# A change to a kernel

A Trainium2 kernel in raw Bass. Each change is traced through the code before it is run; then its result is given, and at the end why.

## The inputs

From the reference program:

~~~python
D_MODEL = 2048
BATCH = 1
SEQ = 256
DEPTH = 1
MEM_LEN = 256
A_HEADS = 6
A_HEAD_DIM = 128
A_KV_RANK = 256
IDX_HEADS = 16
IDX_DIM = 64
TOPK_MAX = 256
Q_BLOCK = 128
B_HEADS = 12
B_KV_HEADS = 2
B_HEAD_DIM = 64
WINDOW = 128
BAND_BLOCK = 128
C_HEADS = 4
C_HEAD_DIM = 128
NUM_BUCKETS = 32
MAX_DISTANCE = 128
EPS = 1e-6
A_WIDTH = A_HEADS * A_HEAD_DIM
B_WIDTH = B_HEADS * B_HEAD_DIM
B_KV_WIDTH = B_KV_HEADS * B_HEAD_DIM
C_WIDTH = C_HEADS * C_HEAD_DIM
N_BRANCH = 3
IN_SIZES = (A_WIDTH, A_KV_RANK, IDX_HEADS * IDX_DIM, IDX_DIM, IDX_HEADS, A_WIDTH,
            B_WIDTH, B_KV_WIDTH, B_KV_WIDTH, B_WIDTH,
            C_WIDTH, C_WIDTH,
            N_BRANCH * D_MODEL)
IN_COLS = sum(IN_SIZES)
N_META = 16
POOL_WIDTH = D_MODEL // 2
POOL_WINDOWS = (2, 4, 8, 16)
N_POOL_GROUPS = len(POOL_WINDOWS)
POOL_GROUP_DIM = POOL_WIDTH // N_POOL_GROUPS
CONV_WIDTH = D_MODEL // 2
CONV_KERNEL = 31
D_FF = 4 * D_MODEL
IN_COLS_2 = POOL_WIDTH + 2 * CONV_WIDTH + 2 * D_MODEL
def setup_inputs(seed=0):
    out = dict(first_inputs(seed))
    for name, value in second_inputs(seed + 1).items():
        if name != "x":
            out[name + "_2"] = value
    return out
def setup_inputs(seed=0):
    import zlib
    import numpy as np
    out = dict(_drawn_inputs(seed))
    spreads = {}
    factors = {'norm_g': 2.907,
     'kv_norm_g': 8.0,
     'idx_k_ln_g': 4.277,
     'idx_k_ln_b': 7.786,
     'q_norm_a': 8.0,
     'k_norm_a': 8.0,
     'q_norm_b': 8.0,
     'k_norm_b': 8.0,
     'sinks_b': 200.0,
     'mem_norm_g': 8.0,
     'q_norm_c': 8.0,
     'k_norm_c': 8.0,
     'gate_bias': 8.0,
     'b_dw_2': 200.0,
     'conv_ln_b_2': 200.0,
     'meta_2': 6.211,
     'g_pre_mix_2': 8.0,
     'pool_scale_2': 8.0,
     'conv_ln_g_2': 64.0,
     'g_post_mix_2': 8.0,
     'g_pre_mlp_2': 8.0,
     'g_post_mlp_2': 8.0}
    for name, (base, spread) in spreads.items():
        noise = np.random.default_rng([zlib.crc32(name.encode()), seed]).standard_normal(out[name].shape)
        drawn = base * np.exp(spread * noise) if base else spread * noise
        out[name] = __import__('jax').numpy.asarray(drawn.astype(out[name].dtype))
    for name, factor in factors.items():
        out[name] = (out[name] * factor).astype(out[name].dtype)
    return out
~~~

## The kernel

This version passes the check below. Parts that the changes do not touch are left out, as marked.

~~~python
import math
from contextlib import ExitStack
import numpy as np
import concourse.bass as bass
from concourse import mybir
F32 = mybir.dt.float32
F32R = mybir.dt.float32r
ALU = mybir.AluOpType
ACT = mybir.ActivationFunctionType
AX = mybir.AxisListType.X
P = 128
D = 2048
KT = D // P
T = 256
META = 16
TM = T + META
A_HEADS, B_HEADS, C_HEADS = 6, 12, 4
IDX_HEADS, IDX_DIM, B_DIM = 16, 64, 64
# ... lines 19 to 24 left out
TAPS = 31
# ... lines 26 to 30 left out
ROW = 512
SLAB = 4
STAGES = 8
COPIES = 16
PAIRS = 4
# ... lines 36 to 38 left out
E_AQ, E_CKV, E_IQ = 0, 6, 8
L_AGATE, L_BQ, L_BGATE, L_CQ, L_CGATE = 0, 6, 12, 18, 22
# ... lines 41 to 63 left out
class Chain:
    def __init__(self, eng, sem):
        self.eng, self.sem, self.n, self.term = eng, sem, 0, 0
    def __call__(self, ins):
        ins.then_inc(self.sem, 1)
        self.n += 1
        self.eng.wait_ge(self.sem, self.n + self.term)
    def put(self, ins):
        ins.then_inc(self.sem, 1)
        self.n += 1
def repeat(eng, count, unroll, body, chain=None, links=0):
    whole = count // unroll
    start = 0
    if whole >= 2:
        n0 = chain.n if chain else 0
        with eng.Fori(0, whole) as i:
            if chain:
                chain.term = i * links
            for u in range(unroll):
                body(i, u)
        if chain:
            assert chain.n - n0 == links, (chain.n - n0, links)
            chain.n, chain.term = n0 + whole * links, 0
# ... lines 87 to 102 stand in the diff
        self.slab0, self.group0 = slab0, group0
        return slab0 + self.steps * self.S, group0 + self.steps * len(self.parts)
    def slab(self, i, u, idx):
        n = self.slab0 + u * self.S + idx
        return n + i * (self.unroll * self.S), n
    def group(self, i, u, part):
        g = self.group0 + u * len(self.parts) + part
        last = self.slab0 + u * self.S + self.ends[part]
        return g + i * (self.unroll * len(self.parts)), g % 2, last + i * (self.unroll * self.S)
def build(nc, A, out):
    ctx = ExitStack()
    with ctx:
        ctx.enter_context(nc.sbuf_tensor("arena", [P, 53200], F32))
        BASE = 16512
        def at(name, kb, shape, dt=F32):
            return nc.alloc_sbuf_tensor_at(name, shape, dt, offset=BASE + int(kb * KB))
        def sem(name):
            return ctx.enter_context(nc.semaphore(name))
# ... lines 121 to 123 left out
        stage_rows = at("stage_rows", 0, [P, STAGES, 2, ROW])
        high_rows = at("high_rows", 32, [P, PAIRS, 2, ROW], F32R)
        low_rows = at("low_rows", 48, [P, PAIRS, 2, ROW], F32R)
# ... lines 127 to 136 left out
        Z = 85
# ... lines 138 to 194 left out
        m_pair = at("m_pair", Z + 64, [P, KT, 2, T], F32R)
        mixed = at("mixed", Z + 16, [P, 2, D])
        mix_gain = at("mix_gain", Z + 32, [P, D])
        gain_rows = at("gain_rows", Z + 40, [P, D])
        first_high = at("first_high", Z + 98, [P, 3, 2, ROW], F32R)
        first_low = at("first_low", Z + 110, [P, 3, 2, ROW], F32R)
# ... lines 201 to 206 stand in the diff
        bias_dram = nc.dram_tensor("bias_rows", [NB, COPIES, 3 * P], F32, kind="Internal")
        iw = small[:, 0:32].rearrange("p (t h) -> p t h", t=2)
        negmax = small[:, 32:36].rearrange("p (b t) -> p b t", b=2)
        denom = small[:, 36:40].rearrange("p (b t) -> p b t", b=2)
        mem_var = small[:, 40:42]
# ... lines 212 to 223 left out
        landed = [sem(f"landed{s}") for s in range(STAGES)]
        issued, high_done, split_done, used, acc_free = sem("issued"), sem("high_done"), sem("split_done"), sem("used"), sem("acc_free")
        act_link, dve_link, pool_link = sem("act_link"), sem("dve_link"), sem("pool_link")
        S = {}
        def s(name):
            if name not in S:
                S[name] = sem(name)
            return S[name]
        starts = bucket_starts()
        A = {n: (v[0] if v.shape[0] == 1 else v) for n, v in A.items()}
# ... lines 234 to 266 left out
        def rs_col(kind, i=0):
# ... lines 268 to 289 left out
        LAST = 4
# ... lines 291 to 294 left out
        class Tokens:
            def __init__(self, pair, first):
                self.pair, self.first = pair, first
            def __getitem__(self, at):
                _, k, half, cols = at
# ... lines 300 to 303 left out
        jobs = {}
        order = [
# ... lines 306 to 313 left out
        for w, b, slabs, before in (("w_up_a", 0, 3, 0), ("w_up_c", 2, 2, 3), ("w_up_b", 1, 3, 5)):
# ... lines 315 to 319 left out
        order += [
# ... lines 321 to 326 left out
            ("conv_out", Job(4, [by_rows(A["w_conv_out_2"], 0, [2] * 4, conv_pair, ("conv_ready", 0))], 4)),
            ("w_o_2", Job(4, [by_rows(A["w_o_2"], 0, [2] * 8, m_pair, ("m_ready", 0))], 2, LAST)),
        ]
        for q in range(4):
            def up_part(group):
                return Part(A["w_up_2"], q * D + group * GROUP, full, rhs_of(u2), ("pair_ready", 24))
# ... lines 333 to 363 stand in the diff
            sp.dma_start((stage_rows if p.by_rows else stage)[:, slot, 0:kt, 0:p.cols], src.rearrange("(k p) n -> p k n", p=P)).then_inc(landed[slot], 16)
        def round_high(act, job, i, u, idx):
            n, n_static = job.slab(i, u, idx)
            p, _, k, kt, _ = job.pieces[idx]
            slot, pr = n_static % STAGES, n_static % PAIRS
            act.wait_ge(landed[slot], 16 * (n_static // STAGES + 1) + i * (16 * (job.unroll * job.S // STAGES)))
            if job is jobs["w_up_first"] and idx < 3:
                act.activation(first_high[:, idx], stage_rows[:, slot], ACT.Copy).then_inc(high_done, 1)
# ... lines 372 to 395 stand in the diff
            def step(i, u, known):
                for idx, (_, part, _, _, last) in enumerate(job.pieces):
                    ahead = u * job.S + idx + PAIRS
                    at = (i * job.unroll + u) * job.S + idx if lead or hold else 0
                    if lead:
                        lead(at)
                    if at_once and last and body:
# ... lines 403 to 422 left out
        def by_tile(pe, job, i, u, between):
            pieces = list(enumerate(job.pieces))[-job.by_tile:]
            for t in range(2):
                for idx, (p, part, k0, kt, _) in pieces:
                    n, n_static = job.slab(i, u, idx)
                    pr = n_static % PAIRS
                    _, bank, _ = job.group(i, u, part)
                    if t == 0:
                        if p.ready:
                            name, before = p.ready
                            pe.wait_ge(s(name), before + (k0 + kt + 1) // 2)
                        pe.wait_ge(split_done, STAGES + n + 1)
                    bk = acc[:, 2 * bank + t, 0:p.cols]
                    for k in range(kt):
                        final = k0 + k == sum(p.slabs) - 1
                        high, low = high_rows[:, pr, k, 0:p.cols], low_rows[:, pr, k, 0:p.cols]
                        x_high, x_low = (p.rows[:, k0 + k, half, t * P:(t + 1) * P] for half in range(2))
                        pe.matmul(bk, x_high, high, start=False, stop=False)
                        pe.matmul(bk, x_high, low, start=False, stop=False)
                        mm = pe.matmul(bk, x_low, high, start=False, stop=final)
                    if t == 1:
                        mm.then_inc(used, 1)
                    if t == 1 and between:
                        between(idx - pieces[0][0])
                if t == 0:
                    mm.then_inc(s("tile0_done"), 1)
        def first_by_tile(pe, job, between):
            g, bank, _ = job.group(0, 0, 0)
            pe.wait_ge(acc_free, g + 1)
            for t in range(2):
                for idx in range(4):
                    n, n_static = job.slab(0, 0, idx)
                    p, _, k0, kt, _ = job.pieces[idx]
                    if t == 0:
                        pe.wait_ge(split_done, STAGES + n + 1)
# ... lines 458 to 460 left out
                    bk = acc[:, 2 * bank + t, 0:p.cols]
                    high_src, low_src = (first_high[:, idx], first_low[:, idx]) if idx < 3 else (high_rows[:, n_static % PAIRS], low_rows[:, n_static % PAIRS])
                    for k in range(kt):
                        x_high, x_low = (p.rows[:, k0 + k, half, t * P:(t + 1) * P] for half in range(2))
                        pe.matmul(bk, x_high, high_src[:, k, :], start=k0 + k == 0, stop=False)
                        pe.matmul(bk, x_high, low_src[:, k, :], start=False, stop=False)
                        mm = pe.matmul(bk, x_low, high_src[:, k, :], start=False, stop=False)
                    if t == 1:
                        mm.then_inc(used, 1)
                    between(t, idx)
        def multiply(pe, job, i, u, beside=None, between=None, first_slab=None):
            for idx, (p, part, k0, kt, last) in enumerate(job.pieces):
                if job.by_tile and i * job.unroll + u == job.steps - 1 and idx >= job.S - job.by_tile:
                    if idx == job.S - job.by_tile:
                        by_tile(pe, job, i, u, between)
                    continue
                if job is jobs["w_up_first"] and idx < 4:
                    if idx == 0:
# ... lines 479 to 484 stand in the diff
                pr = n_static % PAIRS
                by_k = first_slab if idx < 2 else None
                if p.ready and not by_k:
                    name, before = p.ready
# ... lines 489 to 495 stand in the diff
                    first, final = k0 + k == 0, last and k == kt - 1
                    high, low = (v[:, pr, k, 0:p.cols] for v in ((high_rows, low_rows) if p.by_rows else (w_high, w_low)))
                    for t in range(2):
                        bk = acc[:, 2 * bank + t, 0:p.cols]
                        x_high, x_low = (p.rows[:, k0 + k, half, t * P:(t + 1) * P] for half in range(2))
                        pe.matmul(bk, x_high, high, start=first, stop=False)
                        pe.matmul(bk, x_high, low, start=False, stop=False)
                        mm = pe.matmul(bk, x_low, high, start=False, stop=final)
                for j in range(0 if p.rows else p.cols // P):
                    bk = acc[:, 2 * bank + j, :]
                    def tile(w, k):
                        return w[:, pr, k, j * P:(j + 1) * P]
                    if p.width:
                        for k in range(kt):
# ... lines 510 to 514 left out
                            mm = pe.matmul(dst, tile(w_high, k), a, start=False, stop=final)
                        continue
                    opened, ks = k0 == 0, range(kt)
                    if opened:
                        pe.matmul(bk, tile(w_high, 0), p.rhs(0)[0], start=True, stop=False, skip_group_check=True)
                    for k in ks:
                        pe.matmul(bk[:, 0:T], tile(w_low, k), p.rhs(k0 + k)[1], start=False, stop=False, skip_group_check=True)
                    for k in ks[1 if opened else 0:]:
                        mm = pe.matmul(bk, tile(w_high, k), p.rhs(k0 + k)[0], start=False, stop=last and k == kt - 1, skip_group_check=True)
# ... lines 524 to 529 stand in the diff
            return acc[:, 2 * bank:2 * bank + 2, :], g
        def folded(name, group):
            return 2 + jobs[name].group0 + group + 1
        def fold(dve, dst, banks):
            return dve.tensor_reduce(dst, banks.rearrange("p j (h t) -> p j t h", h=2), AX, ALU.add)
        block = ctx.enter_context(nc.Block())
        @block.sync
        def _(sp):
            def other_params():
                sp.dma_start(params[:, N0:PARAMS], A["params"][:, N0:PARAMS]).then_inc(s("params_in"), 16)
                sp.dma_start(relT[:], A["rel_bias_t"]).then_inc(s("params_in"), 16)
                sp.dma_start(sinks, A["sinks_b"].partition_broadcast(P)).then_inc(s("params_in"), 16)
            x_of_rows = A["x"][0] if A["x"].shape[0] == 1 else A["x"]
            for name in names:
                job = jobs[name]
                if name == "mem_kv":
                    xr = x_of_rows
                    for n in range(job.S):
                        if n == 0:
                            sp.dma_start(mem_t[:, 0, :], A["mem_t"][:, 0, :]).then_inc(s("mem_in0"), 16)
                        if n < 2:
                            for k in range(2):
                                if (n, k) == (0, 1):
                                    sp.dma_start(mem_t[:, 1, :], A["mem_t"][:, 1, :]).then_inc(s("mem_in5"), 16)
                                sp.dma_start(stage_rows[:, n, k, :], A["w_mem_kv"][k * P:(k + 1) * P, n * ROW:(n + 1) * ROW]).then_inc(s(f"first_in{n}") if k == 0 else landed[n], 16)
                            sp.sem_inc(issued, 1)
                        else:
                            load_slab(sp, job, 0, 0, n)
                        for c, lo, hi in MEM_AFTER.get(n, ()):
                            sp.dma_start(mem_t[:, lo:hi, :], A["mem_t"][:, lo:hi, :]).then_inc(s(f"mem_in{c}"), 16)
                        if n in X_AFTER:
                            for c in X_AFTER[n]:
                                cols = slice(c * 512, (c + 1) * 512)
                                sp.dma_start(x_in[:, :, cols], xr[:, cols].rearrange("(t p) d -> p t d", p=P)).then_inc(s("x_in"), 16)
                        if n == 9:
                            other_params()
# ... lines 566 to 572 stand in the diff
                    continue
                repeat(sp, job.steps, job.unroll, lambda i, u: [load_slab(sp, job, i, u, idx) for idx in range(job.S)])
            for e in range(8):
                t, r = e // 4, e % 4
                sp.wait_ge(s("rows_ready"), e + 1)
                sp.dma_start(out[0, t * P:(t + 1) * P, r * ROW:(r + 1) * ROW], y_rows[:, t, r * ROW:(r + 1) * ROW]).then_inc(s("stored"), 16)
            sp.wait_ge(s("stored"), 16 * 8)
        @block.gpsimd
        def _(pool):
# ... lines 582 to 598 left out
            pool.dma_start(bias_dram.ap(), brow[:, 0:3 * P].unsqueeze(1).to_broadcast([NB, COPIES, 3 * P])).then_inc(s("bias_out"), 16)
            pool.wait_ge(s("bias_out"), 16)
            for r in range(P // COPIES):
                first = r * COPIES
                pool.wait_ge(used, PAIRS + jobs["early"].slab0 + READ_AT + 2 * r)
# ... lines 604 to 612 left out
            for h in range(A_HEADS):
# ... lines 614 to 616 left out
                pool.tensor_tensor(mk[:, 0:P], toep[:, h, P:T], work[:, 0:P], ALU.add).then_inc(s("masked"), 1)
                pool.tensor_tensor(mk[:, P:3 * P], toep[:, h, :], work[:, P:3 * P], ALU.add).then_inc(s("masked"), 1)
# ... lines 619 to 627 left out
            def load_bias(n):
# ... lines 629 to 633 left out
                cols = slice(branch * D + r * ROW, branch * D + (r + 1) * ROW)
                pool.dma_start(bias_ring[:, n % 2, :], A["gate_bias"][cols].partition_broadcast(P)).then_inc(s(f"bias_in{n % 2}"), 16)
# ... lines 636 to 655 left out
            for q, g in enumerate(POOL_ORDER):
# ... lines 657 to 659 left out
                src = z_pool[:, 2 * g:2 * g + 2, :]
                reach = 1
                for r in range(g + 1):
                    dst = window[:, r % 2, :].rearrange("p (a t) -> p a t", a=2)
                    link(pool.tensor_tensor(dst[:, :, 2 * reach - 1:TM], src[:, :, 2 * reach - 1:TM], src[:, :, reach - 1:TM - reach], ALU.add))
                    src = dst
                    reach *= 2
                pool.sem_inc(s("windowed"), 1)
            pool.wait_ge(used, PAIRS + jobs["conv_out"].slab0)
# ... lines 669 to 677 stand in the diff
                pool.wait_ge(s("row_squared"), e + 1)
                pool.tensor_tensor(v, v, gain_rows[:, r * ROW:(r + 1) * ROW], ALU.mult).then_inc(s("y_scaled"), 1)
        @block.scalar
        def _(act):
            def rounding(name, body=None, beside=None, at_once=False):
                stream(act, round_high, name, body, beside=beside, at_once=at_once)
# ... lines 684 to 693 left out
            def high_unit(pair, gain, q, first):
                act.wait_ge(s("turned_pe"), q + 1)
                for a in range(2):
                    k = 2 * q + a
                    act.activation(pair[:, k, 0, :], aux[:, q % 4, a * T:(a + 1) * T], ACT.Copy, scale=column(gain, k)).then_inc(s("pair_high"), 1)
            def high_mem(k):
                act.activation(mem_pair[:, k, 0, :], mem_t[:, k, :], ACT.Copy, scale=column("mem_norm_g", k)).then_inc(s("pair_high"), 1)
# ... lines 701 to 707 left out
            def row_squares(src, kind, t, done):
                act.activation(junk[:], src[:, t, :], ACT.Square, accum_out=sq[:, RS[kind] + t:RS[kind] + t + 1]).then_inc(s(done), 1)
# ... lines 710 to 714 left out
            for n in range(2):
                act.wait_ge(s(f"first_in{n}"), 16)
                act.activation(high_rows[:, n, 0, :], stage_rows[:, n, 0, :], ACT.Copy).then_inc(s("first_high"), 1)
# ... lines 718 to 720 left out
                act.wait_ge(landed[n], 16)
                act.activation(high_rows[:, n, 1, :], stage_rows[:, n, 1, :], ACT.Copy).then_inc(high_done, 1)
# ... lines 723 to 725 left out
            def mem_evacuate(step, dst):
                banks, group = group_done(act, jobs["mem_kv"], 0, 0, step)
                act.wait_ge(acc_free, 2 + group)
                for t in range(2):
                    act.activation(dst[:, t, :], banks[:, t, :], ACT.Copy).then_inc(s("mem_rows"), 1)
                act.wait_ge(s("mem_rows"), 2 * step + 2)
# ... lines 732 to 1031 left out
            def gate_b_body(i, u, part):
                r = 4 * i + u
                banks, group = group_done(act, jobs["conv_gates"], i, u, part)
                if part == 1:
                    for a in range(2):
                        k = 2 * POOL_ORDER[r] + a
                        act.activation(y_pair[:, k, 0, :], banks[:, a, 0:T], ACT.Copy, scale=column("pool_scale_2", k)).then_inc(s("y_high"), 1)
                    return
                act.wait_ge(acc_free, 2 + group)
# ... lines 1041 to 1043 left out
            def gate_a_body(i, u, part):
# ... lines 1045 to 1048 left out
                act.wait_ge(acc_free, 2 + group)
# ... lines 1050 to 1065 left out
            def mixed_body(i, u, part):
# ... lines 1067 to 1069 left out
                banks, _ = group_done(act, jobs["w_o_2"], i, u)
                for t in range(2):
                    mixed_squares(banks, r, t)
            def high_tile(q, t):
                for a in range(2):
                    k = 2 * q + a
                    act.activation(u2[:, k, 0, t * P:(t + 1) * P], aux[:, q, (2 * a + t) * P:(2 * a + t + 1) * P], ACT.Copy,
                                   scale=column("g_pre_mlp_2", k)).then_inc(s("u2_high"), 1)
            def last_mixed(n):
# ... lines 1079 to 1091 left out
                _, bank, _ = jobs["w_o_2"].group(1, 1, 0)
# ... lines 1093 to 1118 left out
            def beside_up0(n):
# ... lines 1120 to 1123 left out
            def last_down(i, u, part):
                r = 2 * i + u
                for t in range(2):
                    e = 2 * r + t
                    act.wait_ge(s("down"), 24 + e + 1)
                    if e >= 2:
                        act.wait_ge(s("row_squared"), e - 1)
                    act.activation(square[:, e % 2, 0:ROW], y_rows[:, t, r * ROW:(r + 1) * ROW], ACT.Square,
                                   accum_out=row_sums[:, t, r:r + 1]).then_inc(s("row_squared"), 1)
# ... lines 1133 to 1141 stand in the diff
                job = jobs[name]
                if beside:
                    for step in range(job.steps):
                        multiply(pe, job, step // job.unroll, step % job.unroll, beside, between, None if step else first)
                    return
                repeat(pe, job.steps, job.unroll, lambda i, u: multiply(pe, job, i, u))
# ... lines 1148 to 1150 left out
            pe.sem_inc(used, PAIRS)
# ... lines 1152 to 1154 left out
            def turn_unit(src, q, first):
                if q >= 4:
                    pe.wait_ge(s("pair_ready"), first + q - 3)
                for a in range(2):
                    k = 2 * q + a
                    for t in range(2):
                        mm = pe.transpose(aux[:, q % 4, (2 * a + t) * P:(2 * a + t + 1) * P], src[:, t, k * P:(k + 1) * P], ident[:])
                mm.then_inc(s("turned_pe"), 1)
# ... lines 1163 to 1166 left out
            def first_products(n, k):
# ... lines 1168 to 1170 left out
                pe.wait_ge(split_done, STAGES + n + 1)
# ... lines 1172 to 1183 left out
            def head_sums(i):
# ... lines 1185 to 1191 left out
                for t in range(2):
                    for a in range(1 if kind == "ik" else 2):
                        v = square[:, i % 2, a * T + t * P:a * T + (t + 1) * P]
                        if kind == "ik":
                            mm = pe.matmul(aux[:, 1, base + t:base + t + 1], v[0:IDX_DIM, :], ones[0:IDX_DIM, 0:1], start=True, stop=True)
                        elif kind == "ckv":
                            mm = pe.matmul(aux[:, 1, base + t:base + t + 1], v, ones[:, 0:1], start=(a == 0), stop=(a == 1))
                        elif kind == "bq":
                            c = base + t * B_HEADS + 2 * (2 * r + a)
                            mm = pe.matmul(aux[:, 1, c:c + 2], v, halves[:], start=True, stop=True)
                        else:
                            c = base + t * (A_HEADS if kind == "aq" else C_HEADS) + 2 * r + a
                            mm = pe.matmul(aux[:, 1, c:c + 1], v, ones[:, 0:1], start=True, stop=True)
                mm.then_inc(s("summed"), 1)
            def turn_keys(rows, bank, p, done):
                for a in range(2):
                    h = 2 * p + a
                    for t in range(2):
                        mm = pe.transpose(aux[:, bank, (2 * a + t) * P:(2 * a + t + 1) * P], rows[:, t, h * P:(h + 1) * P], ident[:])
                mm.then_inc(s(done), 1)
# ... lines 1212 to 1222 left out
            def beside_early(n):
                if n == 1:
# ... lines 1225 to 1229 left out
                    mm.then_inc(s("ik_products"), 1)
# ... lines 1231 to 1437 left out
        def _(dve):
# ... lines 1439 to 1504 left out
            def splitting(name, body, links=0, beside=None, at_once=False):
                stream(dve, subtract_low, name, body, link, links, beside, at_once=at_once)
# ... lines 1507 to 1742 left out
            def low_scaled(pair, q, bank, first_col, gain, high_sem, past):
                dve.wait_ge(s(high_sem), past + 2 * q + 2)
                for a in range(2):
                    k = 2 * q + a
                    ins = dve.scalar_tensor_tensor(out=pair[:, k, 1, first_col:first_col + T], in0=aux[:, bank, a * T:(a + 1) * T], scalar=column(gain, k),
# ... lines 1748 to 1870 left out
            def conv_taps(count):
                for _ in range(count):
# ... lines 1873 to 1882 left out
                    else:
                        dve.wait_ge(s("conv_taps"), n - 1)
                        ins = dve.scalar_tensor_tensor(out=conv[:, k, :], in0=glu[:, k, tap:tap + T], scalar=w, in1=conv[:, k, :],
# ... lines 1886 to 1929 left out
            def layer_norm_steps(n):
# ... lines 1931 to 1935 left out
                if n == LN_MEAN + 1:
                    dve.wait_ge(s("conv_sum"), 1)
                    link(dve.tensor_scalar(rstd[:, T:2 * T], aux[:, 1, 0:T], 1.0 / CONV_W, None, ALU.mult))
                    for k in range(8):
                        ins = dve.tensor_tensor(conv[:, k, :], conv[:, k, :], rstd[:, T:2 * T], ALU.subtract)
# ... lines 1941 to 1948 left out
                if n == LN_VAR + 1:
                    dve.wait_ge(s("conv_squares"), 1)
                    variance_of(rstd[:, 0:T], aux[:, 0, 0:T], 1.0 / CONV_W, LN_EPS)
                    for k in range(8):
                        ins = dve.tensor_tensor(conv[:, k, :], conv[:, k, :], rstd[:, 0:T], ALU.mult)
# ... lines 1954 to 2006 left out
            def mixed_body(i, u, part):
# ... lines 2008 to 2010 left out
                banks, _ = group_done(dve, jobs["w_o_2"], i, u)
# ... lines 2012 to 2016 left out
                dve.wait_ge(dve_link, link.n)
                dve.sem_inc(acc_free, 1)
            _, last_bank, _ = jobs["w_o_2"].group(1, 1, 0)
            last_banks = acc[:, 2 * last_bank:2 * last_bank + 2, :]
            def add_mixed(r, t):
                v = h_rows[:, t, r * ROW:(r + 1) * ROW]
                dve.scalar_tensor_tensor(out=v, in0=mixed[:, t, r * ROW:(r + 1) * ROW], scalar=rs_2[:, t:t + 1], in1=v,
                                         op0=ALU.mult, op1=ALU.add).then_inc(s("h2_rows"), 1)
            def low_tile(q, t):
                dve.wait_ge(s("u2_high"), 8 * t + 2 * q + 2)
                for a in range(2):
                    k, own = 2 * q + a, slice(t * P, (t + 1) * P)
                    link.put(dve.scalar_tensor_tensor(out=u2[:, k, 1, own], in0=aux[:, q, (2 * a + t) * P:(2 * a + t + 1) * P], scalar=column("g_pre_mlp_2", k),
                                                      in1=u2[:, k, 0, own].bitcast(F32), op0=ALU.mult, op1=ALU.subtract))
                dve.wait_ge(dve_link, link.n)
                dve.sem_inc(s("pair_ready" if t else "tile0_ready"), 1)
            def last_mixed(n):
# ... lines 2034 to 2037 left out
                if t is not None:
# ... lines 2039 to 2045 left out
                    dve.tensor_scalar(rs_2[:, t:t + 1], sums_2[:, t, 3:4], 1.0 / D, rest_2[:, t:t + 1], ALU.mult, ALU.add).then_inc(s("chain_var"), 1)
# ... lines 2047 to 2056 left out
            dve.wait_ge(dve_link, link.n)
# ... lines 2058 to 2071 left out
            def first_body(i, u, part):
                banks, _ = group_done(dve, jobs["w_up_first"], i, u)
# ... lines 2074 to 2077 left out
            def beside_up0(n):
# ... lines 2079 to 2081 left out
            def up_body(name, first=0):
                job = jobs[name]
                def body(i, u, part):
                    banks, _ = group_done(dve, job, i, u, part)
                    g = first + i * job.unroll + u + part
                    u = u + part
                    v = tmp[:, u, 0:2 * T].rearrange("p (a t) -> p a t", a=2)
                    link(fold(dve, v, banks))
                    dve.sem_inc(acc_free, 1)
                    f = tmp[:, u, 0:2 * T]
                    link(dve.scalar_tensor_tensor(out=f, in0=f, scalar=0.0, in1=f, op0=ALU.max, op1=ALU.mult))
# ... lines 2093 to 2116 stand in the diff
                link(dve.tensor_reduce(out_rest, row_sums[:, :, 0:3], AX, ALU.add))
                link(dve.scalar_tensor_tensor(out=out_rest, in0=out_rest, scalar=1.0 / D, in1=eps_3, op0=ALU.mult, op1=ALU.add))
                _, bank, _ = jobs["w_down3"].group(1, 1, 0)
                cols = slice(3 * ROW, 4 * ROW)
                for t in range(2):
                    if t == 0:
# ... lines 2123 to 2126 left out
                    dve.tensor_tensor(v, acc[:, 2 * bank + t, :], v, ALU.add).then_inc(s("down"), 1)
                    dve.wait_ge(s("down"), 24 + 7 + t)
                    link.put(dve.tensor_tensor(tmp[:, t, 0:ROW], v, gain_rows[:, cols], ALU.mult))
                    dve.wait_ge(s("row_squared"), 7 + t)
                    dve.tensor_scalar(out_rs[:, t:t + 1], row_sums[:, t, 3:4], 1.0 / D, out_rest[:, t:t + 1], ALU.mult, ALU.add).then_inc(s("chain_var"), 1)
                    dve.wait_ge(s("chain_root"), 11 + t)
                    link(dve.reciprocal(out_rs[:, t:t + 1], out_rs[:, t:t + 1]))
                    for r in range(4):
                        v = y_rows[:, t, r * ROW:(r + 1) * ROW]
                        if r < 3:
                            dve.wait_ge(s("y_scaled"), 2 * r + t + 1)
                        dve.scalar_tensor_tensor(out=v, in0=v if r < 3 else tmp[:, t, 0:ROW], scalar=out_rs[:, t:t + 1],
# ... lines 2139 to 2146 stand in the diff
                    link(dve.tensor_scalar(eps_3, eps_3, 1.0 / D, EPS, ALU.mult, ALU.add))
                    link(dve.scalar_tensor_tensor(out=eps_3, in0=eps_3, scalar=EPS, in1=eps_3, op0=ALU.mult, op1=ALU.mult))
_NAMES = ["x", "mem", "w_in", "w_kv_up", "sinks_b", "w_mem_kv", "w_up_a", "w_up_b", "w_up_c", "gate_bias", "w_o", "meta_2", "w_in_2",
          "w_pool_grp_2", "w_pool_out_2", "w_conv_out_2", "w_o_2", "g_post_mix_2", "w_up_2", "w_down_2", "g_post_mlp_2"]
def by_features(v):
    return np.asarray(v).reshape(-1, P).T
def laid_out(inputs):
    whole = [name for name, _ in ROWS0 + ROWS1]
# ... lines 2155 to 2175 left out
~~~

## The check

Each version is built for the chip and then run in the instruction-level simulator with its race detector on. The run must end, and the outputs must be finite and agree with the reference within bounds. A version can fail by a data race, a semaphore race, a deadlock, NaN or inf, wrong values, a read of memory that it has not written, or a refusal by the build. The simulator fills memory that was never written with NaN and refuses most reads of bytes that still belong to an earlier tile.

## Change 1, to the kernel above

~~~diff
--- before.py
+++ after.py
@@ -87,16 +87,30 @@
         start = whole * unroll
     for s in range(start, count):
         body(s // unroll, s % unroll)
+LEFT, RIGHT, OUTER, INNER = "left", "right", "outer", "inner"
+SEVENS = (2, 5)
+SEVEN_ORDER = ((0,), (2,), (1,), (3,), (5,), (4,), (6, 7))
 class Part:
     def __init__(self, w, col0, slabs, rhs, ready=None, width=None, cols=GROUP, stride=GROUP, row0=0, rows=None):
         self.w, self.col0, self.slabs, self.rhs, self.width, self.cols, self.stride, self.row0 = w, col0, slabs, rhs, width, cols, stride, row0
         self.ready, self.rows, self.by_rows = ready, rows, cols == ROW
 class Job:
-    def __init__(self, steps, parts, unroll, by_tile=0, in_turns=0):
-        self.steps, self.parts, self.unroll, self.by_tile = steps, parts, unroll, by_tile
+    def __init__(self, steps, parts, unroll, by_tile=0, in_turns=0, sevens=()):
+        self.steps, self.parts, self.unroll, self.by_tile, self.sevens = steps, parts, unroll, by_tile, sevens
         self.pieces = [(p, pn, sum(p.slabs[:q]), kt, q == len(p.slabs) - 1) for pn, p in enumerate(parts) for q, kt in enumerate(p.slabs)]
         if in_turns:
             self.pieces.sort(key=lambda piece: (piece[2], piece[1]) if piece[2] < in_turns else (in_turns + piece[1], piece[2]))
+        self.kinds = [None] * len(self.pieces)
+        if sevens:
+            whole = {(pn, k // 2): (p, pn, k, kt, last) for p, pn, k, kt, last in self.pieces}
+            listed = []
+            for pairs in SEVEN_ORDER:
+                if pairs[0] in sevens:
+                    (a, b), pair = (whole[pn, pairs[0]] for pn in range(2)), pairs[0]
+                    listed += [(a, LEFT), (b, RIGHT), (a, OUTER), (a, INNER)]
+                else:
+                    listed += [(whole[pn, pair], None) for pn in range(2) for pair in pairs]
+            self.pieces, self.kinds = [piece for piece, _ in listed], [kind for _, kind in listed]
         self.ends = {piece[1]: idx for idx, piece in enumerate(self.pieces)}
         self.S = len(self.pieces)
     def place(self, slab0, group0):
@@ -201,6 +215,11 @@
         u2 = at("u2", Z + 48, [P, KT, 2, T], F32R)
         f_pair = at("f_pair", Z + 84, [P, KT, 2, T], F32R)
         y_rows = at("y_rows", Z + 16, [P, 2, D])
+        f_sums = at("f_sums", Z + 32, [P, len(SEVENS), 2, 4, P], F32R)
+        f_raw = at("f_raw", Z + 80, [P, 4, P])
+        seven_u = at("seven_u", Z + 116, [P, ROW])
+        seven_v = at("seven_v", Z + 118, [P, ROW])
+        seven_w = at("seven_w", Z + 120, [P, ROW])
         acc = ctx.enter_context(nc.psum_tensor("acc", [P, 4, 512], F32))
         aux = ctx.enter_context(nc.psum_tensor("aux", [P, 4, 512], F32))
         NB = A_HEADS + B_HEADS
@@ -333,31 +352,36 @@
             if q == 0:
                 order.append(("w_up_first", Job(1, [by_rows(A["w_up_2"], 0, [2] * 8, u2, ("pair_ready", 24))], 1)))
             order.append((f"w_up{q}", Job(6, [up_part(2)], 2) if q == 0 else Job(8, [up_part(0)], 2)))
-            order.append((f"w_down{q}", Job(4, [Part(A["w_down_2"], 0, [2] * 8, None, ("f_ready", 8 * q), cols=ROW, stride=ROW, row0=q * KT, rows=f_pair)], 2, LAST if q == 3 else 0)))
+            if q < 3:
+                order.append((f"w_down{q}", Job(2, [Part(A["w_down_2"], half * ROW, [2] * 8, None, ("f_ready", 8 * q), cols=ROW, stride=2 * ROW, row0=q * KT, rows=f_pair)
+                                                    for half in range(2)], 2, sevens=SEVENS)))
+            else:
+                order.append((f"w_down{q}", Job(4, [Part(A["w_down_2"], 0, [2] * 8, None, ("f_ready", 8 * q), cols=ROW, stride=ROW, row0=q * KT, rows=f_pair)], 2, LAST)))
         slab0 = group0 = 0
         for name, job in order:
             slab0, group0 = job.place(slab0, group0)
-            jobs[name] = job
+            jobs[name], job.name = job, name
         names = [name for name, _ in order]
         stream_of_slabs = [(job, step, idx) for _, job in order for step in range(job.steps) for idx in range(job.S)]
-        ADDED = {}
-        for q in range(3):
-            job = jobs[f"w_down{q}"]
-            for step in range(job.steps - 1):
-                for idx in range(1, job.S, 2):
-                    ADDED[job.slab0 + step * job.S + idx] = len(ADDED)
-        low_added = [sem(f"low_added{b}") for b in range(2)]
-        def wait_added(eng, n):
-            e = ADDED.get(n) if isinstance(n, int) else None
-            if e is not None:
-                eng.wait_ge(low_added[e % 2], 16 * (e // 2 + 1))
+        SUMS_BEFORE = {}
+        for name, job in order:
+            for step in range(job.steps):
+                for idx, kind in enumerate(job.kinds):
+                    if kind == LEFT:
+                        n = job.slab0 + step * job.S + idx
+                        assert n % STAGES < STAGES - 1
+                        SUMS_BEFORE.update({n - 2: (OUTER, n), n - 1: ("first_inner", n), n: (INNER, n)})
+        stage_tiles = stage_rows[:].rearrange("p s k n -> p (s k) n")
+        def slab_landed(eng, n):
+            eng.wait_ge(landed[n % STAGES], 16 * (n // STAGES + 1))
         def load_slab(sp, job, i, u, idx):
             step = i * job.unroll + u
             n, n_static = job.slab(i, u, idx)
             p, _, k, kt, _ = job.pieces[idx]
             slot = n_static % STAGES
+            if job.kinds[idx] in (OUTER, INNER):
+                return
             sp.wait_ge(split_done, n + 1)
-            wait_added(sp, n - STAGES if isinstance(n, int) else None)
             sp.sem_inc(issued, 1)
             rows = slice((p.row0 + k) * P, (p.row0 + k + kt) * P)
             src = p.w[rows, bass.ds(p.col0 + step * p.stride, p.cols)] if p.stride else p.w[POOL_ORDER[step], :, :]
@@ -372,24 +396,39 @@
                 return
             act.wait_ge(used, n + 1)
             src, high = (stage_rows, high_rows) if p.by_rows else (stage, w_high)
-            act.activation(high[:, pr, 0:kt, 0:p.cols], src[:, slot, 0:kt, 0:p.cols], ACT.Copy).then_inc(high_done, 1)
-            if isinstance(n, int) and n in ADDED:
-                act.activation(low_rows[:, pr], stage_rows[:, slot], ACT.Copy, scale=-1.0).then_inc(s("low_negated"), 1)
+            k_from = 1 if job.kinds[idx] == RIGHT else 0
+            act.activation(high[:, pr, k_from:kt, 0:p.cols], src[:, slot, k_from:kt, 0:p.cols], ACT.Copy).then_inc(high_done, 1)
         def subtract_low(dve, job, i, u, idx):
             n, n_static = job.slab(i, u, idx)
             p, _, k, kt, _ = job.pieces[idx]
             slot, pr = n_static % STAGES, n_static % PAIRS
+            if isinstance(n, int) and n in SUMS_BEFORE:
+                weight_sums(dve, *SUMS_BEFORE[n])
             dve.wait_ge(high_done, n + 1)
             if job is jobs["w_up_first"] and idx < 3:
                 dve.tensor_tensor(first_low[:, idx], stage_rows[:, slot], first_high[:, idx].bitcast(F32), ALU.subtract).then_inc(split_done, 1)
                 return
-            if isinstance(n, int) and n in ADDED:
-                dve.wait_ge(split_done, STAGES + n)
-                dve.sem_inc(split_done, 1)
-                return
             src, high, low = (stage_rows, high_rows, low_rows) if p.by_rows else (stage, w_high, w_low)
-            dve.tensor_tensor(low[:, pr, 0:kt, 0:p.cols], src[:, slot, 0:kt, 0:p.cols],
-                              high[:, pr, 0:kt, 0:p.cols].bitcast(F32), ALU.subtract).then_inc(split_done, 1)
+            k_from = 1 if job.kinds[idx] == RIGHT else 0
+            dve.tensor_tensor(low[:, pr, k_from:kt, 0:p.cols], src[:, slot, k_from:kt, 0:p.cols],
+                              high[:, pr, k_from:kt, 0:p.cols].bitcast(F32), ALU.subtract).then_inc(split_done, 1)
+        def weight_sums(dve, kind, n):
+            left, right, outer, inner = (2 * ((n + e) % STAGES) for e in range(4))
+            if kind == OUTER:
+                slab_landed(dve, n)
+                slab_landed(dve, n + 1)
+                dve.wait_ge(split_done, n + 2 + 1)
+                dve.tensor_tensor(stage_tiles[:, outer:outer + 2, :], stage_tiles[:, left:left + 4:3, :],
+                                  stage_tiles[:, right:right + 1, :].to_broadcast([P, 2, ROW]), ALU.add).then_inc(landed[(n + 2) % STAGES], 16)
+            elif kind == "first_inner":
+                slab_landed(dve, n + 2)
+                dve.wait_ge(split_done, n + 3 + 1)
+                dve.tensor_tensor(stage_tiles[:, inner, :], stage_tiles[:, outer, :], stage_tiles[:, right + 1, :], ALU.add).then_inc(s("inner_sum"), 1)
+            else:
+                dve.wait_ge(s("inner_sum"), 1 + sevens_before(n))
+                dve.tensor_tensor(stage_tiles[:, inner + 1, :], stage_tiles[:, inner, :], stage_tiles[:, left + 1, :], ALU.add).then_inc(landed[(n + 3) % STAGES], 16)
+        def sevens_before(n):
+            return sum(1 for at, (kind, _) in SUMS_BEFORE.items() if kind == INNER and at < n)
         def stream(eng, split, name, body=None, chain=None, links=0, beside=None, lead=None, hold=0, at_once=False):
             job = jobs[name]
             tail = -(-PAIRS // job.S)
@@ -479,6 +518,11 @@
                         first_by_tile(pe, job, between)
                     continue
                 n, n_static = job.slab(i, u, idx)
+                if job.kinds[idx]:
+                    seven_products(pe, job, i, u, idx, n)
+                    if beside:
+                        beside((i * job.unroll + u) * job.S + idx)
+                    continue
                 g, bank, _ = job.group(i, u, part)
                 if k0 == 0:
                     pe.wait_ge(acc_free, g + 1)
@@ -489,7 +533,6 @@
                     pe.wait_ge(s(name), before + ((0 if p.stride else 2 * u) + k0 + kt + 1) // 2)
                 if not by_k:
                     pe.wait_ge(split_done, STAGES + n + 1)
-                    wait_added(pe, n)
                 for k in range(kt if p.rows else 0):
                     if by_k:
                         by_k(idx, k)
@@ -524,6 +567,29 @@
                 mm.then_inc(used, 1)
                 if beside:
                     beside((i * job.unroll + u) * job.S + idx)
+        def seven_products(pe, job, i, u, idx, n):
+            p, _, k0, _, _ = job.pieces[idx]
+            kind, pr, pair = job.kinds[idx], n % PAIRS, k0 // 2
+            e, step = SEVENS.index(pair), int(job.name[-1]) * job.steps + i * job.unroll + u
+            (_, one, _), (_, two, _) = (job.group(i, u, part) for part in range(2))
+            if kind == LEFT:
+                pe.wait_ge(s("f_sums_ready"), len(SEVENS) * int(job.name[-1]) + e + 1)
+                if e == 0 and step:
+                    pe.wait_ge(s("sevens_out"), step)
+            pe.wait_ge(split_done, STAGES + n + 1)
+            x1, x2 = ([p.rows[:, k0, half, 0:P] for half in range(2)], [p.rows[:, k0 + 1, half, 0:P] for half in range(2)])
+            x4 = [p.rows[:, k0 + 1, half, P:2 * P] for half in range(2)]
+            sums = [[f_sums[:, e, half, r, :] for half in range(2)] for r in range(4)]
+            products = {LEFT: [(0, x1, aux[:, 0, :], True), (1, x2, acc[:, 2 * one, :], False)],
+                        RIGHT: [(1, sums[3], acc[:, 2 * two, :], False)],
+                        OUTER: [(0, sums[1], aux[:, 1, :], True), (1, sums[0], aux[:, 3, :], True)],
+                        INNER: [(0, sums[2], aux[:, 2, :], True), (1, x4, acc[:, 2 * one + 1, :], False)]}[kind]
+            for k, (x_high, x_low), bk, own in products:
+                high, low = high_rows[:, pr, k, :], low_rows[:, pr, k, :]
+                pe.matmul(bk, x_high, high, start=own and e == 0, stop=False)
+                pe.matmul(bk, x_high, low, start=False, stop=False)
+                mm = pe.matmul(bk, x_low, high, start=False, stop=own and e == len(SEVENS) - 1)
+            mm.then_inc(used, 1)
         def group_done(eng, job, i, u, part=0):
             g, bank, last = job.group(i, u, part)
             eng.wait_ge(used, PAIRS + last + 1)
@@ -566,7 +632,7 @@
                     sp.wait_ge(s("pair_ready"), 8)
                     sp.dma_start(mem_in[:], A["mem"].rearrange("(t p) d -> p t d", p=P)).then_inc(s("mem_rows_in"), 16)
                     continue
-                if name in ("w_down0", "w_down1", "w_down2"):
+                if job.sevens:
                     for step in range(job.steps):
                         for idx in range(job.S):
                             load_slab(sp, job, step // job.unroll, step % job.unroll, idx)
@@ -669,9 +735,6 @@
             pool.dma_start(mix_gain[:], A["g_post_mix_2"].partition_broadcast(P)).then_inc(s("gains_in"), 16)
             pool.dma_start(gain_rows[:], A["g_post_mlp_2"].partition_broadcast(P)).then_inc(s("gains_in"), 16)
             pool.wait_ge(s("gains_in"), 32)
-            for n, e in ADDED.items():
-                pool.wait_ge(s("low_negated"), e + 1)
-                pool.dma_start(low_rows[:, n % PAIRS], stage_rows[:, n % STAGES].bitcast(F32R), accum_op=ALU.add).then_inc(low_added[e % 2], 16)
             for e in range(6):
                 r, t = e // 2, e % 2
                 v = y_rows[:, t, r * ROW:(r + 1) * ROW]
@@ -1133,9 +1196,20 @@
                     if r == 3:
                         act.wait_ge(s("chain_var"), 11 + t)
                         act.activation(out_rs[:, t:t + 1], out_rs[:, t:t + 1], ACT.Sqrt).then_inc(s("chain_root"), 1)
+            def z1_out(q):
+                job = jobs[f"w_down{q}"]
+                inner = max(idx for idx, kind in enumerate(job.kinds) if kind == INNER)
+                def beside(n):
+                    step, idx = n // job.S, n % job.S
+                    if idx == inner:
+                        if q * job.steps + step:
+                            act.wait_ge(s("sevens_out"), q * job.steps + step)
+                        act.wait_ge(used, PAIRS + job.slab0 + n + 1)
+                        act.activation(seven_u[:] if q else y_rows[:, 0, 2 * step * ROW:(2 * step + 1) * ROW], aux[:, 0, :], ACT.Copy).then_inc(s("z1_out"), 1)
+                return beside
             for q in range(4):
                 rounding(f"w_up{q}", beside=beside_up0 if q == 0 else None)
-                rounding(f"w_down{q}", last_down if q == 3 else None)
+                rounding(f"w_down{q}", last_down if q == 3 else None, beside=z1_out(q) if q < 3 else None)
         @block.tensor
         def _(pe):
             def products(name, beside=None, between=None, first=None):
@@ -2093,24 +2167,60 @@
                     hi, lo = f_pair[:, bass.ds(g * 2, 2), 0, :], f_pair[:, bass.ds(g * 2, 2), 1, :]
                     link(dve.tensor_copy(hi, v))
                     dve.tensor_tensor(lo, v, hi.bitcast(F32), ALU.subtract).then_inc(s("f_ready"), 1)
+                    if name != "w_up3" and g in SEVENS:
+                        feature_sums(SEVENS.index(g), f.rearrange("p (b t) -> p b t", b=4))
                 return body
+            def feature_sums(e, f):
+                link(dve.tensor_tensor(f_raw[:, 0:2, :], f[:, 0:4:3, :], f[:, 1:2, :].to_broadcast([P, 2, P]), ALU.subtract))
+                link(dve.tensor_tensor(f_raw[:, 2, :], f_raw[:, 1, :], f[:, 0, :], ALU.add))
+                link(dve.tensor_tensor(f_raw[:, 3, :], f[:, 2, :], f_raw[:, 2, :], ALU.subtract))
+                link(dve.tensor_copy(f_sums[:, e, 0], f_raw[:]))
+                dve.tensor_tensor(f_sums[:, e, 1], f_raw[:], f_sums[:, e, 0].bitcast(F32), ALU.subtract).then_inc(s("f_sums_ready"), 1)
             def down_body(q):
                 job = jobs[f"w_down{q}"]
                 def body(i, u, part):
-                    r = i * job.unroll + u
+                    r = (i * job.unroll + u) * len(job.parts) + part
                     if job.by_tile and r == 3:
                         last_down()
                         return
-                    banks, _ = group_done(dve, job, i, u)
+                    banks, _ = group_done(dve, job, i, u, part)
+                    if job.sevens:
+                        dve.wait_ge(dve_link, link.n)
                     for t in range(2):
                         v = y_rows[:, t, r * ROW:(r + 1) * ROW]
-                        if q == 0:
-                            dve.tensor_copy(v, banks[:, t, :]).then_inc(s("down"), 1)
-                        else:
-                            dve.tensor_tensor(v, banks[:, t, :], v, ALU.add).then_inc(s("down"), 1)
+                        dve.tensor_tensor(v, banks[:, t, :], v, ALU.add).then_inc(s("down"), 1)
                     dve.wait_ge(s("down"), 8 * q + 2 * r + 2)
                     dve.sem_inc(acc_free, 1)
                 return body
+            def sevens_out(q):
+                job = jobs[f"w_down{q}"]
+                z1, z5, z6, z7 = (aux[:, b, :] for b in range(4))
+                inner = max(idx for idx, kind in enumerate(job.kinds) if kind == INNER)
+                def beside(n):
+                    step, idx = n // job.S, n % job.S
+                    y11, y21, y12, y22 = (y_rows[:, t, (2 * step + half) * ROW:(2 * step + half + 1) * ROW] for half in range(2) for t in range(2))
+                    if idx == inner:
+                        dve.wait_ge(used, PAIRS + job.slab0 + n + 1)
+                        if q:
+                            link.put(dve.tensor_tensor(y11, z1, y11, ALU.add))
+                        dve.wait_ge(s("z1_out"), q * job.steps + step + 1)
+                        link(dve.tensor_tensor(seven_u[:], seven_u[:] if q else y11, z6, ALU.subtract))
+                    if idx == inner + 1:
+                        if q == 0:
+                            link.put(dve.scalar_tensor_tensor(out=y12, in0=seven_u[:], scalar=-1.0, in1=z5, op0=ALU.mult, op1=ALU.subtract))
+                            link(dve.tensor_tensor(y21, seven_u[:], z7, ALU.add))
+                            link(dve.scalar_tensor_tensor(out=y22, in0=y21, scalar=-1.0, in1=z5, op0=ALU.mult, op1=ALU.subtract))
+                        else:
+                            link.put(dve.tensor_tensor(seven_w[:], seven_u[:], z5, ALU.add))
+                            link(dve.tensor_tensor(seven_v[:], seven_u[:], z7, ALU.add))
+                            link.put(dve.tensor_tensor(y12, y12, seven_w[:], ALU.subtract))
+                    if idx == inner + 3:
+                        if q:
+                            link.put(dve.tensor_tensor(y21, y21, seven_v[:], ALU.add))
+                            link(dve.tensor_tensor(seven_v[:], seven_v[:], z5, ALU.add))
+                            link(dve.tensor_tensor(y22, y22, seven_v[:], ALU.subtract))
+                        dve.sem_inc(s("sevens_out"), 1)
+                return beside
             def last_down():
                 dve.wait_ge(s("gains_in"), 32)
                 dve.wait_ge(s("row_squared"), 6)
@@ -2139,8 +2249,8 @@
                                                  in1=h_rows[:, t, r * ROW:(r + 1) * ROW], op0=ALU.mult, op1=ALU.add).then_inc(s("rows_ready"), 1)
             splitting("w_up_first", first_body, beside=beside_first, at_once=True)
             for q in range(4):
-                splitting(f"w_up{q}", up_body(f"w_up{q}", 0 if q else 2), 3, beside=None if q else beside_up0)
-                splitting(f"w_down{q}", down_body(q))
+                splitting(f"w_up{q}", up_body(f"w_up{q}", 0 if q else 2), 3, beside=(beside_up0, lambda n: None, lambda n: None, None)[q])
+                splitting(f"w_down{q}", down_body(q), beside=sevens_out(q) if q < 3 else None)
                 if q == 0:
                     dve.wait_ge(s("h2_squared"), 8)
                     link(dve.tensor_reduce(eps_3, sums_3, AX, ALU.add))
~~~

### Trace

1. Hunks in order.
 - `Job` gains `sevens`, `kinds` and a reordered `pieces`.
 - New SBUF: `f_sums` Z+32..40, `f_raw` Z+80..82, `seven_u/v/w` Z+116..122.
 - `w_down0..2` become 2 steps of two 512-column parts. The `ADDED` path (`low_negated`, `low_added`, Pool DMAs) goes away.
 - `SUMS_BEFORE`, `slab_landed` and `weight_sums` form weight sums in stage slots, with `landed` and `inner_sum`.
 - `round_high` and `subtract_low` use `k_from`. PE gets `seven_products` on `aux` 0..3 and `acc`.
 - SP unrolls on `job.sevens`. ACT gets `z1_out`. DVE gets `feature_sums`, a new `down_body`, `sevens_out`, and `beside` for w_up1 and w_up2.

2. Piece order. Pair 0 gives idx 0,1; pair 2 gives 2..5 (LEFT, RIGHT, OUTER, INNER); pair 1 gives 6,7; pair 3 gives 8,9; pair 5 gives 10..13; pair 4 gives 14,15; pairs 6,7 give 16,17 (part 0) and 18,19 (part 1). S=20 and `ends={0:17,1:19}`. OUTER and INNER carry part 0, but idx 17 overwrites them in `ends`. The `last` flags sit at 17 and 19 only. Slabs per job are 40, a multiple of 8 and of 4, and groups stay 4.

3. Is the algebra right? With `f` blocks b0=A11, b1=A21, b2=A12, b3=A22: raw0=A11-A21, raw1=A22-A21, raw2=A22-A21+A11, raw3=A12-raw2. Stage tiles: left=B11,B21; right=B12,B22; `left:left+4:3` picks B11 and B22, so outer=(B11+B12, B22+B12); inner=(B11+B12+B22, that+B21).
 - y12: z6-z1-z5+raw3·B22 reduces to A11B12+A12B22.
 - y21: (z1-z6)+z7+A22·(all four) reduces to A21B11+A22B21.
 - y22: -(z1-z6+z7)-z5 reduces to A21B12+A22B22.
 - y11: z1+A12B21.
 The q=0 and q>0 branches have the same signs. Values agree.

4. PSUM flags. LEFT e=0 opens `aux[0]`, OUTER opens 1 and 3, INNER opens 2; `stop` comes on the third matmul at e=1. The `acc` targets use `start=False`: 2*one and 2*one+1 were opened at idx 0, 2*two at idx 1. Each is its own bank, so no start clears another group's bits.

5. Stage slots. For LEFT slab n, OUTER runs before split n-2 and waits `landed` for n and n+1, plus `split_done>=n+3`. Slot (n+2)%8 held slab n-6, whose split raises the count to 8+(n-6)+1=n+3. The inner slot held n-5, hence n+4. With slab0≡0, LEFT slots are 2,2,6,6; at slot 6 left=12, right=14, outer=0, inner=2. SP loads n+1 on `split_done>=n+2`, long met, so DVE does not wait for itself. SP skips the computed slabs.

6. Can `landed` be met by a wrong increment? Each slab adds 16 once: DMA, or DVE after both tiles (INNER waits `inner_sum` first). DVE adds for n+2 after split n-6, which followed ACT's wait on the earlier 16. The DMA or DVE sum that fills n+10 waits `split_done>=n+11`, after split n+2. Ordered on both sides. A DVE instruction incrementing by 16 departs from the Trainium skill's overview, which gives compute increments of 1; whether the builder objects is not shown, so this stays a small H risk.

7. Does anything still read what was skipped? RIGHT rounds and splits only k=1, and its product uses k=1 alone. Slots of left and right are reloaded only after splits n and n+1, later on DVE than their last sum read. `issued` is no longer raised for computed slabs; no printed line waits on it after this point.

8. `f_sums` reads. `g` runs 2..7 in w_up0 (first=2) and 0..7 in w_up1 and w_up2, where `beside` asks for the static path, so `g in SEVENS` gets integers; the stream's unrolling lines are left out. PE waits `f_sums_ready>=2q+e+1`. `f_pair` k0 and k0+1 were written earlier on the same DVE queue, which is strict FIFO. Reuse at q+1 follows the `used` of the w_up(q+1) group, later on PE than w_down q.

9. Space and aliases. The end is Z+122=207 KB, 211968 bytes from BASE against 212800 in the arena, and `first_low` already ended there. `f_sums` covers `mix_gain`, dead once `u2` exists; `f_raw` covers `m_pair`, last read by w_o_2; `seven_*` cover `first_low`, read in w_up_first. Other tensors in these ranges would be in left-out lines. ACT's y11 write over `mixed` follows `used`, hence `pair_ready`, hence the mixed reads.

10. `aux` reuse. PE LEFT e=0 waits `sevens_out>=step` (0 skipped, 1..5). DVE raises it at idx 16, after `link` waits covering all aux reads, and it waited `z1_out`. PE can run to idx 19 meanwhile, and DVE at 16 needs `used` for no slab past idx 16. No cycle. ACT waits `sevens_out` before overwriting `seven_u`, too.

11. DVE chain in `sevens_out`. At idx 14, `seven_w` is put and `link` on `seven_v` waits for both; y12 is put. At idx 16, y21 reads `seven_v` and is put, then `seven_v` is rewritten in place: a read followed by a later write on one engine, with no wait between them. `down_body` waits the link before touching y. Each operation takes at most one PSUM input. The `down` totals remain 8 per q, so `24 + e + 1` still fits.

12. Bank sharing: for q>0, DVE reads z1 into y11 after `used`, before its `z1_out` wait, while ACT copies the same `aux[0]`. The skill's PSUM page counts read against read on one bank and quadrant as a collision. What orders them? Nothing printed. In time, assuming both streams split before `beside`, ACT finishes rounding slab 17 and at once copies 512 elements, while DVE must first split 1024 elements of slab 17 after that same `high_done`; so the reads likely do not overlap. They are two reads with identical data, so no value depends on their order. It is the weak point if unordered read pairs are reported.

13. Weighing: values, counts, slots and waits close. Ranked risks are the z1 read pair on `aux[0]` (B, only if reads are compared) and the DVE increment of 16 (H). The riskiest new write is into the stage slots, closed by `dve.wait_ge(split_done, n + 2 + 1)` and its n+3 partner. A pass is forecast, with B as the main alternative.

Verdict before the run: it passes the check (chance of passing: 66 in 100).

### Result

The version failed with a data race.

~~~text
PsumBankConflict: PSUM bank conflict (core 0): DVE READ(aux) and the earlier Activation READ(aux) both use PSUM bank 4, partitions 0-31, and nothing orders them: the earlier instruction is Activation instruction #955 and engine DVE is only synchronized with Activation instructions through #954.
Prior Instruction I-5259 : ACT Activation wait:S[used]>=573 out=[dt.float32@seven_u_134_set:[[512, 128], [1, 512]]] in=[dt.float32@aux_set:[[2048, 128], [1, 512]], 0, 1, 0] func=ActivationFunctionType.Copy  update:S[z1_out]++1
Current Instruction I-19685 : DVE TensorTensor wait:S[used]>=573 out=[dt.float32@y_rows_131_set:[[4096, 128], [1, 512]]] in=[dt.float32@aux_set:[[2048, 128], [1, 512]], dt.float32@y_rows_131_set:[[4096, 128], [1, 512]]] op=AluOpType.add  update:S[dve_link]++1
~~~

## Trying a fix

Step 12 found this fault: Activation #955 is the `z1_out` copy and the DVE add forms `y11`, both released only by `used>=573` on `aux[0]`, bank 4. A repair can order the reads; the existing `z1_out` wait does so once it precedes the add.

~~~diff
--- before.py
+++ after.py
@@ -2202,7 +2202,7 @@
                     if idx == inner:
                         dve.wait_ge(used, PAIRS + job.slab0 + n + 1)
+                        dve.wait_ge(s("z1_out"), q * job.steps + step + 1)
                         if q:
                             link.put(dve.tensor_tensor(y11, z1, y11, ALU.add))
-                        dve.wait_ge(s("z1_out"), q * job.steps + step + 1)
                         link(dve.tensor_tensor(seven_u[:], seven_u[:] if q else y11, z6, ALU.subtract))
                     if idx == inner + 1:
~~~

The ACT copy raises `z1_out` when it completes, so the DVE add can no longer meet it in `aux[0]`; the next ACT copy waits `sevens_out`, raised after that add. ACT's copy needs only `used` and the previous `sevens_out`, so no cycle arises, and no count changes. The other `aux` banks are read by DVE alone here. The remaining risk is a fault in the later q>0 lines, such as the in-place `seven_v`. Chance of passing: 85 in 100.

The patched version passed the check.

The run confirms that moving the `z1_out` wait is enough for the check; the patched version was not run on a chip. The patch cures the fault and keeps the whole change. It gives up only the overlap of the two reads of z1. In the cause, "both released only by `used>=573`" is too strong: the copy also follows `act.wait_ge(s("sevens_out"), q * job.steps + step)`, which does not order it against this step's add.

## Why change 1 failed

The Trainium skill's PSUM page decides it: two engines on one bank and quadrant at once collide, read against read included. Before the change, `w_down0` to `w_down2` left their products in `acc`, DVE alone evacuated them, and `rounding` got no body there. On a chip, if the two overlap, that page reports an error status and mostly wrong read data. The chip case was not run.

The trace in hindsight. Step 12 reached the right pair and answered "What orders them? Nothing printed." It then excused the finding twice.

First, it argued from timing, "ACT finishes rounding slab 17 and at once copies", resting on an assumed order inside `stream`. Elapsed time is not a semaphore.

Second, it wrote "two reads with identical data, so no value depends on their order". That speaks of order, but the hazard is overlap: the PSUM page that step 12 cited says colliding reads mostly get wrong data.

Step 13 ranked the pair first, but only as "B, only if reads are compared"; it wrote that "values, counts, slots and waits close" and forecast a pass. For q = 1 and 2 no wait orders the pair on any schedule, so the waits did not close and the forecast should have been a failure.

Step 10 rightly says that DVE "waited `z1_out`" by the time it raises `sevens_out`. That covers the z6 subtraction and the release of the banks, but not the z1 add placed before it.

Step 5 took `slab0` as a multiple of 8 and so placed the LEFT slabs in slots 2 and 6. The printed wait is `PAIRS + job.slab0 + n + 1` = 573, with n 13 or 33, so that job's `slab0` is 555 or 535 and its LEFT slots are 5 and 1. This does no harm, since the slot arithmetic needs only what `assert n % STAGES < STAGES - 1` checks.

The second risk, DVE adding 16 to `landed`, is also in the patched version, and the check accepted it.

To carry over. When a change lets two engines access one PSUM bank in the same quadrant, reads included, look for a wait, or a chain of waits, that leads from the completion of one access to the start of the other. Neither matching data nor estimated timing replaces it.
